# A change to a kernel

A Trainium2 kernel in Tile. Each change is traced through the code before it is run; then its result is given, and at the end why.

## The inputs

From the reference program:

~~~python
D_MODEL = 1024
BATCH = 1
SEQ = 512
DEPTH = 1
DEC_BATCH = 8
DEC_SEQ = 4
PAST_LEN = 4096
PAGE_SIZE = 128
N_HEADS = 8
HEAD_DIM = 64
ATT_WIDTH = N_HEADS * HEAD_DIM
CONV_CH = D_MODEL // 2
CONV_WIDTH = 31
FFN_HIDDEN = -(-8 * D_MODEL // (3 * 256)) * 256
PLE_DIM = 256
Q_BLOCK = 128
LN_EPS = 1e-5
SB_BIAS_INIT = -6.0
DEEPNORM_ALPHA = (2.0 * DEPTH) ** 0.25
DEEPNORM_BETA = (8.0 * DEPTH) ** -0.25
IN_SPLITS = (CONV_CH, CONV_CH, ATT_WIDTH, ATT_WIDTH, ATT_WIDTH, D_MODEL, D_MODEL)
IN_COLS = sum(IN_SPLITS)
kernel_name = 'hybrid_conformer_conv_stickbreaking_decoder_step'
_first_inputs = setup_inputs
_narrow_inputs = setup_inputs
~~~

The reference program's inputs, by name, type and shape:

~~~text
x_prompt: float32 [1, 512, 1024]
x_sample: float32 [8, 4, 1024]
p_prompt: float32 [1, 1, 512, 256]
p_sample: float32 [1, 8, 4, 256]
cache_k: float32 [1, 320, 128, 8, 64]
cache_v: float32 [1, 320, 128, 8, 64]
state_conv: float32 [1, 8, 30, 512]
page_table: int32 [8, 32]
w_in: float32 [1, 1024, 4608]
sb_bias: float32 [1, 8]
conv_w: float32 [1, 31, 512]
conv_b: float32 [1, 512]
conv_ln_g: float32 [1, 512]
conv_ln_b: float32 [1, 512]
w_conv_proj: float32 [1, 512, 1024]
w_att_proj: float32 [1, 512, 1024]
w_out: float32 [1, 1024, 1024]
ln1_g: float32 [1, 1024]
ln1_b: float32 [1, 1024]
w_ffn_up: float32 [1, 1024, 5632]
w_ffn_down: float32 [1, 2816, 1024]
w_ple_gate: float32 [1, 1024, 1024]
w_ple: float32 [1, 256, 1024]
ln2_g: float32 [1, 1024]
ln2_b: float32 [1, 1024]
~~~

## The kernel

This version passes the check below. Parts that the changes do not touch are left out, as marked.

~~~python
from contextlib import ExitStack
import numpy as np
import concourse.bass as bass
import concourse.tile as tile
from concourse import mybir
from concourse._compat import with_exitstack
F32 = mybir.dt.float32
F32R = mybir.dt.float32r
I32 = mybir.dt.int32
AF = mybir.ActivationFunctionType
ALU = mybir.AluOpType
PSUM = bass.MemoryType.PSUM
ALPHA = 2.0 ** 0.25
EPS = 1e-5
LNEXP = "natural_log_exp_and_others"
NEG = -1e30
NT = 544
HT = 272
KW = 31
NPG = 32
POOL = 320
NA = 4
EMB = (1, 1)
FA = []
for _c in range(NA):
    FA += [("wp", _w) for _w in range(2) if EMB[_w] == _c] + [("up", 2 * _c), ("up", 2 * _c + 1)]
GN = [("in", 20), ("ga", 8), ("gc", 8), ("ap", 4), ("cp", 4), ("wo", 8), ("wo2", 6),
      ("fa", len(FA)), ("fb", 2 * NA), ("up", 44 - 2 * NA), ("pg", 8), ("dn", 22)]
BASE, NU = {}, 0
for _n, _c in GN:
    BASE[_n] = NU
    NU += _c
SRC = list(range(BASE["wo2"])) + [BASE["wo"] + 5 - _i for _i in range(6)]
SRC += [BASE["wo2"] + _i for _i in range(len(FA))]
SRC += [BASE["wo2"] + FA.index(("up", _i)) for _i in range(2 * NA)]
SRC += [BASE["wo2"] + len(FA) + _i for _i in range(NU - BASE["up"])]
CW, CB, CG, CBB, L1G, L1B, L2G, L2B, SBR, SBH = 0, 124, 128, 132, 136, 144, 152, 160, 168, 169
CV = 177
ID, MK, MN, SEL = 0, 128, 256, 272
CC = 400
class At:
    def __init__(self, t):
        self.t = t
class Weave:
    def __init__(self):
        self.t = self.act = self.dve = self.pool = self.dma = 0.0
        self.ready, self.free, self.read, self.owner = {}, {}, {}, {}
        self.sides = []
    def on(self, *aps):
        return At(max(self.ready.get(a.name, 0.0) for a in aps))
    def op(self, clock, us, out, reads):
        start = max([getattr(self, clock), self.t] + [self.ready.get(a.name, 0.0) for a in reads])
        setattr(self, clock, start + us)
        self.ready[out.name] = max(self.ready.get(out.name, 0.0), start + us + LAT)
    def take(self, tag, tile, bufs=1):
        q = self.owner.setdefault(tag, [])
        q.append(tile.name)
        if len(q) > bufs:
            self.free[tile.name] = self.read.get(q.pop(0), 0.0)
    def bank(self, tag):
        return lambda: not self.owner.get(tag) or self.read.get(self.owner[tag][0], 1e9) <= self.t
    def add(self, gen, prio=0):
        self.sides.append([prio, gen, self.t, None])
        self.sides.sort(key=lambda s: s[0])
    def when(self, at, fn):
        def gen():
            yield at
            more = fn()
            if more is not None:
                yield from more
        self.add(gen(), -1)
    def step(self, s):
        try:
            r = next(s[1])
        except StopIteration:
            self.sides.remove(s)
            return
        s[2], s[3] = self.t, None
        if isinstance(r, At):
            s[2] = r.t
        elif callable(r):
            s[3] = r
        elif r is not None:
            s[2] = self.t + r
    def run(self, main):
        m = [9, main, 0.0, None]
        self.sides.append(m)
        while self.sides:
            for s in self.sides:
                if s[2] <= self.t and (s[3] is None or s[3]()):
                    self.step(s)
                    break
            else:
                nxt = [s[2] for s in self.sides if s[2] > self.t]
                nxt += [x for x in self.read.values() if x > self.t]
                nxt += [x for x in (self.act, self.dve, self.dma - DMA_AHEAD) if x > self.t]
                if not nxt:
                    raise RuntimeError("streams wait for one another")
                self.t = min(nxt) + 1e-6
class Engine:
    def __init__(self, wv, eng, clock):
        self.wv, self.eng, self.clock = wv, eng, clock
        self.table = None
    def __getattr__(self, name):
        fn = getattr(self.eng, name)
        def call(**kw):
            fn(**kw)
            out = kw["out"]
            reads = [v for k, v in kw.items() if k != "out" and hasattr(v, "space")]
            n = 1
            for d in out.shape[1:]:
                n *= d
            psum = any(a.space == PSUM for a in reads + [out])
            if self.clock == "act":
                ptr = sum(hasattr(kw.get(k), "space") for k in ("scale", "bias"))
                us = (n + (61 if psum else 112) + 56 * ptr) / 1200.0
                f = kw["func"]
                if f in (AF.Exp, AF.Ln, AF.Sigmoid) and self.table != (f == AF.Sigmoid):
                    self.table = f == AF.Sigmoid
                    us += 1.3
                reads = reads[:len(reads) - ptr]
            elif self.clock == "pool":
                us = (2 * n + 100) / 960.0
            else:
                ptr = sum(hasattr(kw.get(k), "space") for k in ("scalar", "scalar1", "scalar2", "initial"))
                if name in ("tensor_scalar", "tensor_copy") and not psum:
                    n = n / 2
                us = (n + 66 + 58 * ptr) / 960.0
            self.wv.op(self.clock, us, out, reads)
            for a in reads:
                if a.space == PSUM:
                    self.wv.read[a.name] = getattr(self.wv, self.clock) + LAT
        return call
@with_exitstack
def step_kernel(ctx: ExitStack, tc: tile.TileContext, xT, pT, kv, state, pt, W, cv, cc, yT, kT, vT, cvo):
    nc = tc.nc
    wv = Weave()
    T = nc.tensor
    V, S, G = Engine(wv, nc.vector, "dve"), Engine(wv, nc.scalar, "act"), Engine(wv, nc.gpsimd, "pool")
    con = ctx.enter_context(tc.tile_pool(name="con", bufs=1))
    big = ctx.enter_context(tc.tile_pool(name="big", bufs=1))
    ps = ctx.enter_context(tc.tile_pool(name="ps", bufs=1, space=PSUM))
    flag = set()
    on = wv.on
    def done(f):
        return lambda: f in flag
    def slot(name, shape=(128, 2, NT), dt=F32):
        return big.tile(list(shape), dt, tag="s", bufs=NSLOT, name=name)
    def tmp(name):
        return big.tile([128, NT], F32, tag="t", bufs=4, name=name)
    def gps(name="g"):
        t = ps.tile([128, 2, 512], F32, tag="g", bufs=2, name=name)
        wv.take("g", t, 2)
        return t
    def bank(tag):
        t = ps.tile([128, 512], F32, tag=tag, bufs=1, name=tag)
        wv.take(tag, t)
        return t
    def moved(ap):
        n = 4
        for d in ap.shape:
            n *= d
        wv.dma = max(wv.dma, wv.t + 1.5) + n / 0.357e6
    def load(eng, out, in_):
        eng.dma_start(out=out, in_=in_)
        moved(out)
        wv.ready[out.name] = wv.dma + 1.5
    def store(out, in_):
        nc.scalar.dma_start(out=out, in_=in_)
        moved(in_)
        wv.act = max(wv.act, wv.t) + 0.06
    def mm(us, out, lhsT, rhs, start, stop):
        T.matmul(out, lhsT=lhsT, rhs=rhs, start=start, stop=stop)
        wv.t = max(wv.t, wv.ready.get(lhsT.name, 0.0), wv.ready.get(rhs.name, 0.0), wv.free.get(out.name, 0.0)) + us
        wv.ready[out.name] = wv.t + 0.2
    def tr(out, in_):
        T.transpose(out, in_, ident)
        wv.t = max(wv.t, wv.ready.get(in_.name, 0.0), wv.free.get(out.name, 0.0)) + 0.11
        wv.ready[out.name] = wv.t + 0.2
    def halves(x):
        return x.rearrange("p (s c) -> p s c", s=2)
    def split(hi, lo, src, *then):
        n = 1
        for d in src.shape[1:]:
            n *= d
        def end(clock, us):
            return max(wv.t, wv.ready.get(src.name, 0.0), getattr(wv, clock)) + us
        near = src.space != PSUM
        if near and end("dve", (n / 2 + 66) / 960) + VBIAS < end("act", (n + 112) / 1200):
            V.tensor_copy(out=hi, in_=src)
        else:
            S.activation(out=hi, in_=src, func=AF.Copy)
        def low():
            e = G if near and end("pool", (2 * n + 100) / 960) + GBIAS < end("dve", (n + 66) / 960) else V
            e.tensor_tensor(out=lo, in0=src, in1=hi.bitcast(F32), op=ALU.subtract)
            flag.update(then)
# ... lines 197 to 206 left out
        def last():
            S.activation(out=out, in_=t, func=AF.Exp, scale=-1.0)
            flag.add(then)
            if more is not None:
                wv.when(on(out), more)
        def mid():
            V.tensor_tensor(out=t, in0=r, in1=t, op=ALU.add)
            wv.when(on(t), last)
        wv.when(on(t), mid)
    cvt = con.tile([128, CV], F32, name="cvt")
    cct = con.tile([128, CC], F32, name="cct")
    ptt = con.tile([1, 8 * NPG], I32, name="ptt")
    on_m = con.tile([128, 128], F32, name="on_m")
    qblk = con.tile([128, 8, 4, 32], F32, name="qblk")
    ks = con.tile([128, 4, 32], F32, name="ks")
    o_s = con.tile([128, 4, 2, 16], F32, name="o_s")
    sga_s = con.tile([128, 8, 32], F32, name="sga_s")
    cg_s = con.tile([128, 8, 32], F32, name="cg_s")
    anew = con.tile([128, 2, 128], F32, name="anew")
    cnew = con.tile([128, 2], F32, name="cnew")
    eps = con.tile([128, 1], F32, name="eps")
# ... lines 228 to 230 left out
    def held(u):
        return "s" if HOLD <= u < NU - 2 else "w"
    def w_load(u):
        if u in SLOTTED:
            raw[u] = slot("wq", (128, 1024))
        else:
            raw[u] = big.tile([128, 1024], F32, tag="wr", bufs=3, name="wr")
            cur["raw"] += 1
        load(nc.sync, raw[u], W[SRC[u]])
    def w_split(u):
        kind = held(u)
        if kind == "s":
            h, lo = slot("wh", (128, 1024), dt=F32R), slot("wl", (128, 1024), dt=F32R)
        else:
            h = big.tile([128, 1024], F32R, tag="wh", bufs=2, name="wh")
            lo = big.tile([128, 1024], F32R, tag="wl", bufs=2, name="wl")
            cur["w"] += 1
        hl[u] = (h, lo)
        if u not in SLOTTED:
            cur["raw"] -= 1
        split(h, lo, raw.pop(u), ("w", u))
    def loader():
        for u in range(NU):
            if u in FIRST:
                continue
            if u in SLOTTED:
                yield lambda: u * 8 <= cur["pos"] + 8 * WAHEAD
            else:
                yield lambda: u * 8 <= cur["pos"] + 32 and cur["raw"] < 3
            w_load(u)
    def splitter():
        for u in range(1, NU):
            yield lambda: u in raw and u * 8 <= cur["pos"] + 15
            if held(u) == "w":
                yield lambda: cur["w"] < 2
            yield on(raw[u])
            w_split(u)
    def weight(pos):
        h, lo = hl[pos // 8]
        i = pos % 8
        return h[:, i * 128:(i + 1) * 128], lo[:, i * 128:(i + 1) * 128]
    def used(pos):
        if pos % 8 == 7:
            u = pos // 8
            if held(u) in cur:
                cur[held(u)] -= 1
            del hl[u]
    FULL = ((0, HT), (HT, NT))
    PROMPT = ((0, 512),)
    def passes(p, cols, k, nk, w, x):
        wh, wl = w
        xh, xl = x
        for a, b, st, sp in ((wh, xh, k == 0, False), (wh, xl, False, False), (wl, xh, False, k == nk - 1)):
            for s, c0, c1 in cols:
                mm((c1 - c0) * 4.25e-4, p[:, s, :c1 - c0], a, b[:, c0:c1], st, sp)
    def products(p, cols, nk, rhs, base, last=True):
        for k in range(nk):
            pos = base + k
            cur["pos"] = max(cur["pos"], pos)
            yield lambda: ("w", pos // 8) in flag and rhs(k) is not None
            w = weight(pos)
            yield on(*w, *rhs(k))
            if k == 0:
                yield At(wv.free.get(p.name, 0.0))
            passes(p, cols, k, nk, w, rhs(k))
            del w
            if last:
                used(pos)
            yield
    def gemm(rhs, nk, out, cols=FULL):
        p = gps()
        base = cur["next"]
        cur["next"] += nk
        yield from products(p, [(s, a, b) for s, (a, b) in enumerate(cols)], nk, rhs, base)
        out.append(p)
    def norm(xs, sc, n, tag, buf, total, each, gain=None):
        acc, sq = buf[0][:, :, :n], [b[:, :, :n] for b in buf[2:]]
        mean, t = buf[1][:, 0:1, :n], buf[1][:, 1, :n]
        cuts = [(c, min(c + HT, n)) for c in range(0, n, HT)]
        yield on(total)
        for a, b in cuts:
            yield wv.bank(tag)
            p = bank(tag)
            mm((b - a) * 1.7e-3, p[:, :b - a], on_m, total[:, a:b], True, True)
            S.activation(out=mean[:, 0, a:b], in_=p[:, :b - a], func=AF.Copy, scale=sc)
        yield on(mean)
        for x in xs:
            V.tensor_tensor(out=x, in0=x, in1=mean.to_broadcast([128, 2, n]), op=ALU.subtract)
        for i, x in enumerate(xs):
            yield on(x)
            q = sq[i % len(sq)] if i else acc
            S.activation(out=q, in_=x, func=AF.Square)
            if i:
                yield on(q)
                V.tensor_tensor(out=acc, in0=acc, in1=q, op=ALU.add)
        V.tensor_tensor(out=t, in0=acc[:, 0], in1=acc[:, 1], op=ALU.add)
        yield on(t)
        y = buf[1][:, 0:1, :n]
        t_ = buf[0][:, 0, :n]
        for a, b in cuts:
            yield wv.bank(tag)
            pv = bank(tag)
            mm((b - a) * 1.7e-3, pv[:, :b - a], on_m, t[:, a:b], True, True)
            v = pv[:, :b - a]
            ya, ta = y[:, 0, a:b], t_[:, a:b]
            S.activation(out=ta, in_=v, func=AF.Ln, bias=eps[:, 0:1], scale=sc)
            S.activation(out=ya, in_=ta, func=AF.Exp, scale=-0.5)
            yield on(ya)
            V.tensor_tensor(out=ta, in0=ya, in1=ya, op=ALU.mult)
            V.scalar_tensor_tensor(out=ta, in0=v, scalar=EPS / sc, in1=ta, op0=ALU.add, op1=ALU.mult)
            V.tensor_scalar(out=ta, in0=ta, scalar1=-0.5 * sc, scalar2=1.5, op0=ALU.mult, op1=ALU.add)
            V.tensor_tensor(out=ya, in0=ya, in1=ta, op=ALU.mult)
        for i, x in enumerate(xs):
            if gain is None:
                V.tensor_tensor(out=x, in0=x, in1=y.to_broadcast([128, 2, n]), op=ALU.mult)
            else:
                for e in range(2):
                    j = gain + 2 * i + e
                    V.scalar_tensor_tensor(out=x[:, e], in0=x[:, e], scalar=cvt[:, j:j + 1], in1=y[:, 0],
                                           op0=ALU.mult, op1=ALU.mult)
                yield on(x)
            each(i)
            yield
    def norm_room():
        q = [slot("ln") for i in range(2)]
        f = [t.rearrange("p a c -> p (a c)") for t in q]
        v = [x[:, a:a + 2 * HT] for a in (0, 2 * HT) for x in f]
        return [x.rearrange("p (a c) -> p a c", a=2) for x in v]
    def chain1(zb, l):
        S.activation(out=l, in_=zb, func=AF.Abs)
        S.activation(out=l, in_=l, func=AF.Exp, scale=-1.0)
        S.activation(out=l, in_=l, func=AF.Ln, bias=1.0)
    def scan(l, p, init):
        V.tensor_tensor_scan(out=p[:, ::-1], data0=p[:, ::-1], data1=l[:, ::-1], initial=init,
                             op0=ALU.add, op1=ALU.add)
    def relu(p, zb):
        V.tensor_scalar(out=p, in0=zb, scalar1=0.0, scalar2=None, op0=ALU.max)
    def minus(zb, p):
        V.tensor_tensor(out=zb, in0=zb, in1=p, op=ALU.subtract)
    def chain3(zb):
        S.activation(out=zb, in_=zb, func=AF.Exp)
    x_hl, x_tiles = [], []
    qk = []
    v_sb = {}
    ohl = []
    kv_t = {}
    n_scan = [0]
    NCH = 32
    def prefetch():
        for c in range(NCH):
            r, n = divmod(c, 16)
            reg = {}
            for part in range(2):
                for jj in range(2):
                    yield lambda: cur["kv"] < NKV
                    cur["kv"] += 1
                    t = big.tile([128, 2, 2, 512], F32, tag="kv", bufs=NKV, name="kv")
                    for j in range(2):
                        for g in range(2):
                            yield lambda: wv.dma - wv.t < DMA_AHEAD
                            col = (4 * r + 2 * jj + j) * NPG + 30 - 2 * n + g
                            if part == 0:
                                reg[col] = nc.sync.value_load(ptt[0:1, col:col + 1], min_val=0, max_val=POOL - 1)
                            load(nc.sync, t[:, j, g, :],
                                 kv[bass.ds(reg[col], 1), :, part * 512:(part + 1) * 512].rearrange("o p c -> (o p) c"))
                    kv_t[c, part, jj] = t
                    del t
        flag.add("kv")
    def d_tiles():
        return (big.tile([128, 256], F32, tag="dz", bufs=2, name="dz"),
                big.tile([128, 256], F32, tag="dl", bufs=2, name="dl"))
    def d_sum():
        return big.tile([128, 256], F32, tag="dp", bufs=1, name="dp")
    z_t = {}
    def scores():
        for c in range(NCH):
            r = c // 16
            yield lambda: (c, 0, 1) in kv_t and c - n_scan[0] < 2
            yield on(*[kv_t[c, 0, jj] for jj in range(2)])
            yield KMARGIN
            yield wv.bank("z")
            z = bank("z")
            for m in range(4):
                for j in range(4):
                    mm(0.127, z[32 * j:32 * j + 32, :256].rearrange("p (g c) -> p g c", g=2),
                       qblk[:, 4 * r + j, m, :], kv_t[c, 0, j // 2][:, j % 2, :, m * 128:(m + 1) * 128], m == 0, m == 3)
            del kv_t[c, 0, 0], kv_t[c, 0, 1]
            cur["kv"] -= 2
            zb, l = d_tiles()
            S.activation(out=zb, in_=z[:, :256], func=AF.Identity, bias=cvt[:, SBR:SBR + 1])
            chain1(zb, l)
            z_t[c] = (zb, l)
            del zb, l
    def decode():
        yield on(qblk, ks)
        for r in range(2):
            yield wv.bank("z")
            z = bank("z")
            for m in range(4):
                for j in range(4):
                    mm(0.06, z[32 * j:32 * j + 32, :16], qblk[:, 4 * r + j, m, :],
                       ks[:, m, 16 * r:16 * r + 16], m == 0, m == 3)
            (zb, l), p = d_tiles(), d_sum()
            V.scalar_tensor_tensor(out=zb[:, :16], in0=z[:, :16], scalar=cvt[:, SBR:SBR + 1],
                                   in1=cct[:, MN:MN + 16], op0=ALU.add, op1=ALU.add)
            chain1(zb[:, :16], l[:, :16])
            yield on(l)
            relu(p[:, :16], zb[:, :16])
            scan(l[:, :16], p[:, :16], 0.0)
            minus(zb[:, :16], p[:, :16])
            yield on(zb)
            chain3(zb[:, :16])
            V.tensor_copy(out=cnew[:, r:r + 1], in_=p[:, 0:1])
            V.tensor_copy(out=anew[:, r, 112:128], in_=zb[:, :16])
            yield on(anew)
            yield wv.bank("tp")
            tp = bank("tp")
            tr(tp[:, :128], anew[:, r])
            V.tensor_copy(out=anew[:, r], in_=tp[:, :128])
        wv.add(scores(), 1)
        for r in range(2):
            carry = cnew[:, r:r + 1]
            yield wv.bank("av")
            av = bank("av")
            for n in range(16):
                c = 16 * r + n
                yield lambda: c in z_t
                zb, l = z_t.pop(c)
                yield on(l)
                p = d_sum()
                relu(p, zb)
                scan(p, l, carry)
                minus(zb, l)
                carry = l[:, 0:1]
                n_scan[0] += 1
                yield on(zb)
                chain3(zb)
                yield on(zb)
                yield 0.2
                yield wv.bank("tp")
                tp = bank("tp")
                for g in range(2):
                    tr(tp[:, g * 128:(g + 1) * 128], zb[:, g * 128:(g + 1) * 128])
                at = p
                S.activation(out=at, in_=tp[:, :256], func=AF.Copy)
                yield on(at)
                yield 0.2
                yield lambda: (c, 1, 1) in kv_t
                kvs = [kv_t.pop((c, 1, jj)) for jj in range(2)]
                yield on(*kvs)
                for g in range(2):
                    for j in range(4):
                        mm(0.235, av[32 * j:32 * j + 32, :], at[:, g * 128 + 32 * j:g * 128 + 32 * j + 32],
                           kvs[j // 2][:, j % 2, g, :], n == 0 and g == 0, False)
                del kvs, zb, l, at, p
                cur["kv"] -= 2
                yield
            yield lambda: ("vs", r) in v_sb
            for j in range(4):
                mm(0.235, av[32 * j:32 * j + 32, :], anew[:, r, 32 * j:32 * j + 32], v_sb["vs", r], False, True)
            ob = big.tile([128, 512], F32, tag="t", bufs=4, name="ob")
            S.activation(out=ob, in_=av, func=AF.Copy)
            yield on(ob)
            yield wv.bank("tp")
            tp = bank("tp")
            for m in range(4):
                mm(0.11, tp[:, m * 32:m * 32 + 32], ob[:, m * 128:(m + 1) * 128],
                   cct[:, SEL + m * 32:SEL + m * 32 + 32], True, True)
            for hh in range(2):
                V.tensor_copy(out=o_s[64 * hh:64 * hh + 64, :, r, :],
                              in_=tp[64 * hh:64 * hh + 64, :128].rearrange("p (m f c) -> p m f c", m=4, f=2)[:, :, hh, :])
        flag.add("dec")
    pa = {"live": 0, "next": 0}
    def pa_pair(idx, m, tiles):
        rows = [slice(0, 64), slice(64, 128)]
        free = wv.bank("z"), wv.bank("tp")
        yield lambda: free[0]() and free[1]()
        zs = bank("z"), bank("tp")
        seg, n = [], 0
        for i in tiles:
            w = 128 * (i + 1)
            for z, r in zip(zs, rows):
                mm(w * 1.7e-3, z[:, n:n + w], qk[m][r, 0, 128 * i:128 * i + 128], qk[m][r, 1, :w], True, True)
            seg.append((i, n, w))
            n += w
        ab = []
        for hh, z in enumerate(zs):
            h = 2 * m + hh
            a, b = slot("pa", (128, 2, 512)), tmp("pb")
            S.activation(out=a[:, 0, :n], in_=z[:, :n], func=AF.Identity, bias=cvt[:, SBH + h:SBH + h + 1])
            ab.append((a[:, 0], a[:, 1], b))
        del zs, z, a, b
        for zb, l, b in ab:
            yield on(zb)
            for i, c, w in seg:
                d = zb[:, c + w - 128:c + w]
                G.tensor_tensor(out=d, in0=d, in1=cct[:, MK:MK + 128], op=ALU.add)
        for zb, l, b in ab:
            yield on(zb)
            chain1(zb[:, :n], l[:, :n])
        for zb, l, b in ab:
            yield on(l)
            relu(b[:, :n], zb[:, :n])
            for i, c, w in seg:
                scan(l[:, c:c + w], b[:, c:c + w], 0.0)
            minus(zb[:, :n], b[:, :n])
        for zb, l, b in ab:
            yield on(zb)
            chain3(zb[:, :n])
        del b
        ab = [x[:2] for x in ab]
        yield lambda: m in v_sb and pa["next"] == idx
        for zb, l in ab:
            yield on(zb)
            yield 0.2
            yield wv.bank("tp")
            tp = bank("tp")
            for c in range(0, n, 128):
                tr(tp[:, c:c + 128], zb[:, c:c + 128])
            S.activation(out=l[:, :n], in_=tp[:, :n], func=AF.Copy)
            del tp
        yield on(*[l for zb, l in ab])
        yield 0.2
        if tiles[0] == 0:
            yield wv.bank("o")
            pa["o"] = bank("o")
        for i, c, w in seg:
            for kt in range(i + 1):
                for r, (zb, l) in zip(rows, ab):
                    mm(0.125, pa["o"][r, 128 * i:128 * i + 128], v_sb[m][:, kt * 128 + r.start:kt * 128 + r.stop],
                       l[:, c + kt * 128:c + (kt + 1) * 128], kt == 0, kt == i)
        if tiles[0] == 3:
            t = slot("ohl", (128, 2, 512), dt=F32R)
            split(t[:, 0], t[:, 1], pa["o"], ("oh", m))
            ohl.append((t[:, 0], t[:, 1]))
        pa["live"] -= 1
        pa["next"] += 1
    def prompt_attention():
        idx = 0
        for m in range(4):
            yield done(("k", m))
            for tiles in ((0, 1), (2,), (3,)):
                yield lambda: pa["live"] < PLIVE and wv.act < wv.t + 1.0
                pa["live"] += 1
                wv.add(pa_pair(idx, m, tiles), 2)
                idx += 1
                yield PSTEP
        yield lambda: pa["live"] == 0 and not any(("k", m) not in flag for m in range(4))
        qk.clear()
        for m in range(4):
# ... lines 581 to 584 left out
    def conv():
        for g in range(2):
            c2 = slot("c")
            for e in range(2):
# ... lines 589 to 595 left out
                for k in range(KW):
# ... lines 597 to 603 left out
                    if k % 2:
                        yield lambda: wv.dve < wv.t + CAHEAD
                for s in range(0, 8, 4):
                    t = tmp("cs")[:, :16 * KW].rearrange("p (s q k) -> p s q k", q=4, k=KW)
                    for q in range(4):
                        V.tensor_tensor(out=t[:, :, q], in0=us_[:, s:s + 4, q:q + KW],
                                        in1=cvt[:, CW + i * KW:CW + (i + 1) * KW].unsqueeze(1)
                                        .to_broadcast([128, 4, KW]), op=ALU.mult)
                    yield lambda: wv.dve < wv.t + CAHEAD
                    V.tensor_reduce(out=b_[:, s:s + 4], in_=t, op=ALU.add, axis=mybir.AxisListType.X)
                    del t
                V.tensor_scalar(out=b_, in0=b_, scalar1=cvt[:, CB + i:CB + i + 1], scalar2=None, op0=ALU.add)
                yield lambda: wv.dve < wv.t + CAHEAD
                del u, us_, a
                if i == 1:
                    tot = big.tile([128, NT], F32, tag="tot", bufs=1, name="tot")
# ... lines 620 to 624 left out
        def each(g):
            x = cp[g]
            for e in range(2):
                i = 2 * g + e
                V.tensor_scalar(out=x[:, e], in0=x[:, e], scalar1=cvt[:, CG + i:CG + i + 1],
                                scalar2=cvt[:, CBB + i:CBB + i + 1], op0=ALU.mult, op1=ALU.add)
# ... lines 631 to 652 left out
    def project(nk, lhs, wt, out):
# ... lines 654 to 663 left out
        a = big.tile([128, 256], F32, tag="dz", bufs=2, name="a_s")
# ... lines 665 to 672 left out
    def sample_tail():
        ws, wo = [], []
        yield done("kv")
        def fetch():
            for ww, b, nb in ((ws, "ap", 2), (wo, "wo", 4)):
                for h in range(nb):
                    yield lambda: cur["kv"] < NKV
                    cur["kv"] += 1
                    w = big.tile([128, 2, 1024], F32, tag="kv", bufs=NKV, name="wa")
                    for e in range(2):
                        load(nc.sync, w[:, e, :], W[BASE[b] + 2 * h + e])
                    ww.append(w)
                    del w
# ... lines 686 to 689 left out
        m_s = big.tile([128, 8, 32], F32, tag="dl", bufs=2, name="m_s")
        res = big.tile([128, 8, 32], F32, tag="dl", bufs=2, name="r_s")
# ... lines 692 to 710 left out
        sq = big.tile([128, 256], F32, tag="dp", bufs=1, name="sq_s")
        yst = big.tile([128, 256], F32, tag="dz", bufs=2, name="y_s")
        y, t = yst[:, :32], yst[:, 32:64]
        def tree(src):
            for n in (128, 64, 32):
                V.tensor_tensor(out=sq[:, :n], in0=src[:, :n], in1=src[:, n:2 * n], op=ALU.add)
                src = sq
        def mean():
            yield on(sq)
            yield wv.bank("av")
            p = bank("av")
            mm(0.06, p[:, :32], on_m, sq[:, :32], True, True)
            ps_.append(p[:, :32])
            yield
# ... lines 725 to 763 left out
            def low():
                for e in range(2):
                    V.scalar_tensor_tensor(out=lo[:, e, c0:c1], in0=x[:, e], scalar=bs[e],
                                           in1=h[:, e, c0:c1].bitcast(F32), op0=ALU.add, op1=ALU.subtract)
                flag.add(("x1", s, g))
            wv.when(on(h), low)
        yield from norm(xs, 1.0, c1 - c0, tag, norm_room(), tot1[0][:, c0:c1], each, L1G)
    def norms1():
        yield from norm1(0, 0, HT, "woA", "o")
        yield from norm1(1, HT, 512, "woB", "o")
        yield done("rs")
        r_t.clear()
        rr.clear()
# ... lines 777 to 793 left out
    def residual():
        x_hl.clear()
        for g in range(4):
            yield lambda: wv.dve < wv.t + CAHEAD
            h, lo = (t.bitcast(F32) for t in x_tiles[g])
            r = slot("rr")
            V.tensor_tensor(out=r, in0=h, in1=lo, op=ALU.add)
            x_tiles[g] = h = lo = None
            yield lambda: wv.dve < wv.t + CAHEAD
            V.tensor_scalar(out=r, in0=r, scalar1=ALPHA, scalar2=None, op0=ALU.mult)
            rr.append(r)
# ... lines 805 to 808 left out
    def main():
# ... lines 810 to 812 left out
        h0, l0 = (big.tile([128, 1024], F32R, tag=n, bufs=2, name=n) for n in ("wh", "wl"))
# ... lines 814 to 854 left out
        def xin(k):
            return x_hl[k] if k < len(x_hl) else None
        def glu(i, u, p, t):
            yield done(("sg", i))
            yield on(t, p)
            V.tensor_tensor(out=u[:, 30:302], in0=p[:, 0, :HT], in1=t[:, :HT], op=ALU.mult)
            V.tensor_tensor(out=u[:, 302:542], in0=p[:, 1, :240], in1=t[:, HT:512], op=ALU.mult)
            V.tensor_tensor(out=u[:, 542:814].rearrange("p (s c) -> p s c", s=8)[:, :, 30:34],
                            in0=p[:, 1, 240:HT].rearrange("p (s q) -> p s q", q=4),
                            in1=t[:, 512:544].rearrange("p (s q) -> p s q", q=4), op=ALU.mult)
            flag.add(("u", i))
            yield on(u)
            store(cvo[i], u[:, 512:814])
# ... lines 868 to 912 left out
                    def sample():
                        yield wv.bank("tp")
                        tp = bank("tp")
                        for r in range(2):
                            tr(tp[:, r * 128:(r + 1) * 128], vt[:, 400 + 16 * r:528 + 16 * r])
                        V.tensor_copy(out=vs[:, :, m * 128:(m + 1) * 128],
                                      in_=tp[:, :256].rearrange("p (r c) -> p r c", r=2))
                        if m == 3:
                            v_sb["vs", 0], v_sb["vs", 1] = vs[:, 0], vs[:, 1]
# ... lines 922 to 955 left out
            yield from gemm(lambda k: silu[k], 4, o)
            yield done(("gc", c))
            t = gate_c[c // 2][:, c % 2]
            V.tensor_tensor(out=halves(t), in0=o[0][:, :, :HT], in1=halves(t), op=ALU.mult)
            G.tensor_copy(out=cg_s[:, c], in_=t[:, 512:544])
            t = t[:, 0:512]
            V.tensor_tensor(out=t, in0=t, in1=ga[c // 2][:, c % 2, 0:512], op=ALU.add)
            h = slot("m", (128, 2, 512), dt=F32R)
            split(h[:, 0], h[:, 1], t, ("mh", c))
            m_hl.append((h[:, 0], h[:, 1]))
        silu.clear()
        yield done("rr")
        tot1.append(big.tile([128, NT], F32, tag="tot", bufs=1, name="tot1"))
        flag.add("m")
        for c in range(8):
            yield done(("mh", c))
        gate_c.clear()
        ga.clear()
        wv.add(norms1(), NPRIO)
        base = cur["next"]
        cur["next"] += 14 * 8
        for s, (c0, c1, a) in enumerate(((0, HT, 0), (256, 512, 16))):
            first = None
            for c in (range(7, -1, -1) if s else range(8)):
                b = base + (8 * c if s == 0 or c >= 6 else 64 + 8 * (5 - c))
                p = gps()
                yield from products(p, [(0, c0, c1)], 8, lambda k: m_hl[k], b, s == 1 or c < 6)
                t, d = tot1[0][:, c0 + a:c1], r_t[c][:, c0 + a:c1]
                V.tensor_tensor(out=d, in0=p[:, 0, a:c1 - c0], in1=d, op=ALU.add)
                if first is not None:
                    G.tensor_tensor(out=t, in0=t if first is True else first, in1=d, op=ALU.add)
                first = d if first is None else True
            flag.add("wo" + "AB"[s])
            if s == 0:
                p_raw = slot("p")
                load(nc.sync, p_raw.rearrange("p a c -> p (a c)"), pT[0])
        first = t = d = p = None
        m_hl.clear()
        yield on(p_raw)
        h, lo = slot("ph", dt=F32R), slot("pl", dt=F32R)
        split(h, lo, p_raw, "ph")
        ph = [(h[:, e], lo[:, e]) for e in range(2)]
        p_raw = h = lo = None
        pw, pp = [], []
        def embed(n, base):
            for c in range(len(pw), n):
                p = gps()
                yield done("ph")
                yield from products(p, [(s, a, b) for s, (a, b) in enumerate(FULL)], 2, lambda k: ph[k],
                                    base + 8 * FA.index(("wp", c // 4)) + 2 * (c % 4))
                if c % 2 == 0:
                    pp.append(slot("pw"))
                pw.append(pp[c // 2][:, c % 2])
                S.activation(out=halves(pw[c]), in_=p[:, :, :HT], func=AF.Copy)
        for g in range(4):
            yield done(("x1", 0, g))
        def xin1(k):
            return x1[k]
        hs = []
        sp = {"buf": None, "left": 0}
        def h_tile():
            part = []
            for e in range(2):
                if sp["left"] == 0:
                    if NA <= len(hs) < NA + 10:
                        sp["buf"] = big.tile([128, 3, NT], F32R, tag="kv", bufs=NKV, name="h")
                        sp["left"] = 3
                    else:
                        sp["buf"] = slot("h", dt=F32R)
                        sp["left"] = 2
                sp["left"] -= 1
                part.append(sp["buf"][:, sp["left"]])
            hs.append(tuple(part))
        def gate(pg, t):
            S.activation(out=t, in_=pg, func=AF.Sigmoid)
            wv.when(on(t), lambda: V.tensor_tensor(out=t, in0=pg, in1=t, op=ALU.mult))
        def gated(pu, t, t1, hi, lo, then):
            V.tensor_tensor(out=t, in0=pu, in1=t, op=ALU.mult)
            wv.when(on(t), lambda: split(hi, lo, t1, then))
        base = cur["next"]
        cur["next"] += 8 * (len(FA) + 2 * NA)
        for s, (c0, c1) in enumerate(FULL):
            if s:
                ph.clear()
                yield lambda: all(("x1", i, g) in flag for i in (1, 2) for g in range(4))
            for c in range(NA):
                if s == 0:
                    yield from embed(4 * sum(e <= c for e in EMB), base)
                    h_tile()
                t = tmp("sg")[:, :HT]
                for i in range(2):
                    p = gps()
                    yield from products(p, [(0, c0, c1)], 8, xin1, base + 8 * (len(FA) + 2 * c + i if s else FA.index(("up", 2 * c + i))))
                    if i == 0 and s == 0:
                        sigmoid(t, p[:, 0, :HT], t, t, ("fg", c),
                                lambda p=p, t=t: V.tensor_tensor(out=t, in0=p[:, 0, :HT], in1=t, op=ALU.mult))
                    elif i == 0:
                        gate(p[:, 0, :HT], t)
                    else:
                        if s == 0:
                            yield done(("fg", c))
                        gated(p[:, 0, :HT], t, t, hs[c][0][:, c0:c1], hs[c][1][:, c0:c1], ("h", c, s))
        p = t = None
        for c in range(NA, 22):
            o = []
            yield from gemm(xin1, 8, o)
            t = tmp("sg")
            gate(o[0][:, :, :HT], halves(t))
            o = []
            yield from gemm(xin1, 8, o)
            h_tile()
            gated(o[0][:, :, :HT], halves(t), t, *hs[c], ("h", c, 1))
        ss = []
        for c in range(8):
            o = []
            yield from gemm(xin1, 8, o)
            t = tmp("sg")
            S.activation(out=halves(t), in_=o[0][:, :, :HT], func=AF.Sigmoid)
            d = pw[c]
            xh, xl = x1[c]
            V.scalar_tensor_tensor(out=d, in0=d, scalar=1.0, in1=t, op0=ALU.mult, op1=ALU.mult)
            V.scalar_tensor_tensor(out=d, in0=xh.bitcast(F32), scalar=ALPHA, in1=d, op0=ALU.mult, op1=ALU.add)
            V.scalar_tensor_tensor(out=d, in0=xl.bitcast(F32), scalar=ALPHA, in1=d, op0=ALU.mult, op1=ALU.add)
            ss.append(d)
        x1.clear()
        nc.scalar.preload_act_table_set(LNEXP)
        tot2 = big.tile([128, NT], F32, tag="tot", bufs=1, name="tot2")
        for c in range(22):
            yield done(("h", c, 1))
        for c in range(8 - NLAST):
            o = []
            yield from gemm(lambda k: hs[k], 22, o)
            V.tensor_tensor(out=halves(ss[c]), in0=o[0][:, :, :HT], in1=halves(ss[c]), op=ALU.add)
            if c:
                V.tensor_tensor(out=tot2, in0=ss[0] if c == 1 else tot2, in1=ss[c], op=ALU.add)
        def norm2(s):
            c0 = HT * s
            xs = [r[:, :, c0:c0 + HT] for r in pp]
            def each(g):
                x = xs[g]
                for e in range(2):
                    i = 2 * g + e
                    S.activation(out=x[:, e], in_=x[:, e], func=AF.Identity, scale=cvt[:, L2G + i:L2G + i + 1],
                                 bias=cvt[:, L2B + i:L2B + i + 1])
                    nc.sync.dma_start(out=yT[i][:, c0:c0 + HT], in_=x[:, e])
            yield from norm(xs, 1.0, HT, "oz"[s], norm_room(), tot2[:, c0:c0 + HT], each)
        def evac2(i, s, p):
            x = ss[8 - NLAST + i][:, HT * s:HT * s + HT]
            V.tensor_tensor(out=x, in0=p, in1=x, op=ALU.add)
            tt = tot2[:, HT * s:HT * s + HT]
            V.tensor_tensor(out=tt, in0=tt, in1=x, op=ALU.add)
            if i == NLAST - 1:
                wv.add(norm2(s), 5)
        base = cur["next"]
        pl = [gps() for i in range(NLAST)]
        for s, cs in enumerate(FULL):
            for i in range(NLAST):
                yield from products(pl[i], [(s,) + cs], 22, lambda k: hs[k], base + 22 * i, s == 1)
                evac2(i, s, pl[i][:, s, :HT])
    with tc.manual_schedule():
        wv.run(main())
LAT = 0.2
VBIAS = 2.0
GBIAS = 2.0
DMA_AHEAD = 5.0
CAHEAD = 1
WAHEAD = 5
PSTEP = 1.0
PLIVE = 2
NSLOT = 26
NKV = 7
KMARGIN = 1.0
NPRIO = 0
NLAST = 2
HOLD = BASE["dn"] + (8 - NLAST) * 22 // 8
ORDER = [(w, m) for m in range(4) for w in "qkbav"]
FIRST = [ORDER.index((w, m)) for m in range(4) for w in "qk"]
SLOTTED = [*FIRST, *range(BASE["wo"], BASE["wo2"] + 3)]
def _units(w):
    kk, cn = w.shape[0] // 128, w.shape[1] // 128
    t = w.reshape(kk, 128, cn, 128).transpose(2, 0, 1, 3).reshape(kk * cn // 8, 8, 128, 128)
    return t.transpose(0, 2, 1, 3).reshape(kk * cn // 8, 128, 1024)
def layout(d):
    d = {k: np.asarray(v) for k, v in d.items()}
    x = np.concatenate([d["x_prompt"][0], d["x_sample"].reshape(32, 1024)], axis=0).T
    p = np.concatenate([d["p_prompt"][0, 0], d["p_sample"][0].reshape(32, 256)], axis=0).T
    xT = x.reshape(4, 2, 128, 544).transpose(0, 2, 1, 3).reshape(4, 128, 1088)
    pT = p.reshape(1, 2, 128, 544).transpose(0, 2, 1, 3).reshape(1, 128, 1088)
    kv = np.empty((POOL, 128, 1024), np.float32)
    kv[:, :, :512] = d["cache_k"][0].reshape(POOL, 128, 4, 128).transpose(0, 3, 2, 1).reshape(POOL, 128, 512)
    kv[:, :, 512:] = d["cache_v"][0].reshape(POOL, 128, 512)
    st = np.zeros((4, 128, 8, 34), np.float32)
    st[:, :, :, :30] = d["state_conv"][0].transpose(2, 0, 1).reshape(4, 128, 8, 30)
    wi = d["w_in"][0]
    ga_ = _units(wi[:, 4608 - 1024:])
    ap = _units(d["w_att_proj"][0])
    a, b = _units(wi[:, 0:512]), _units(wi[:, 512:1024])
    up = d["w_ffn_up"][0]
    ug, uu = _units(up[:, :2816]), _units(up[:, 2816:])
    q, k, v = _units(wi[:, 1024:1536]), _units(wi[:, 1536:2048]), _units(wi[:, 2048:2560])
    W = [{"q": q, "k": k, "v": v, "a": a, "b": b}[w][m:m + 1] for w, m in ORDER]
    W += [ga_, _units(wi[:, 2560:3584]), ap, _units(d["w_conv_proj"][0])]
    W += [_units(d["w_out"][0])]
    wu = {"up": np.stack([ug, uu], axis=1).reshape(44, 128, 1024), "wp": _units(d["w_ple"][0])}
    W += [wu[n][i:i + 1] for n, i in FA] + [wu["up"][2 * NA:]]
    W += [_units(d["w_ple_gate"][0]), _units(d["w_ffn_down"][0])]
    def cols(v):
        return v.reshape(-1, 128).T
    cv = np.concatenate(
        [d["conv_w"][0].T.reshape(4, 128, KW).transpose(1, 0, 2).reshape(128, 124)]
        + [cols(d[n][0]) for n in ("conv_b", "conv_ln_g", "conv_ln_b", "ln1_g", "ln1_b", "ln2_g", "ln2_b")]
        + [np.tile(np.repeat(d["sb_bias"][0], 4), 4)[:, None], np.tile(d["sb_bias"][0][None], (128, 1))], axis=1)
    cc = np.zeros((128, CC), np.float32)
    cc[:, ID:ID + 128] = np.eye(128)
    i = np.arange(128)
    cc[:, MK:MK + 128] = np.where(i[None] < i[:, None], 0.0, NEG)
    j16 = np.arange(16)
    cc[:, MN:MN + 16] = np.where((j16[None] // 4 == i[:, None] // 32) & (j16[None] % 4 < i[:, None] % 4), 0.0, NEG)
    for m in range(4):
        for hh in range(2):
            for j in range(4):
                for q in range(4):
                    cc[32 * j + 4 * (2 * m + hh) + q, SEL + m * 32 + hh * 16 + j * 4 + q] = 1.0
    return {"xT": xT, "pT": pT, "kv": kv, "state": st.reshape(4, 128, 272),
            "pt": d["page_table"].reshape(1, 256).astype(np.int32), "W": np.concatenate(W), "cv": cv, "cc": cc}
OUTS = {"yT": (8, 128, 544), "kT": (4, 128, 544), "vT": (4, 128, 544), "cvo": (4, 128, 302)}
def unlayout(r):
    def tok(a):
        t = a.reshape(-1, 544).T
        return t[:512], t[512:]
    yp, ys = tok(r["yT"])
    kp, ks = tok(r["kT"])
    vp, vs = tok(r["vT"])
    c = r["cvo"].reshape(512, 302)
    cs = c[:, 30:].reshape(512, 8, 34)[:, :, 4:].transpose(1, 2, 0)
    k = np.ascontiguousarray
    return (k(yp[None]), k(ys.reshape(8, 4, 1024)), k(kp.reshape(1, 1, 512, 8, 64)), k(vp.reshape(1, 1, 512, 8, 64)),
            k(c[:, :30].T[None, None]), k(ks.reshape(1, 8, 4, 8, 64)), k(vs.reshape(1, 8, 4, 8, 64)), k(cs[None]))
def kernel(**inputs):
    import concourse.bacc as _bacc
    from concourse.bass_utils import run_bass_kernel_spmd as _run
    nc = _bacc.Bacc("TRN2", target_bir_lowering=False, num_devices=1, dynamic_dma_scratch_size=1024)
    arrays, args = {}, []
    for name, a in layout(inputs).items():
        a = np.ascontiguousarray(a)
        arrays[f"in_{name}"] = a
        args.append(nc.dram_tensor(f"in_{name}", a.shape, mybir.dt.from_np(a.dtype), kind="ExternalInput").ap())
    for name, shape in OUTS.items():
        args.append(nc.dram_tensor(f"out_{name}", shape, F32, kind="ExternalOutput").ap())
    with tile.TileContext(nc) as tc:
        step_kernel(tc, *args)
    r = _run(nc, [arrays], core_ids=[0])
    return unlayout({n: r.results[0][f"out_{n}"] for n in OUTS})
~~~

## The check

Each version is built for the chip and then run in the instruction-level simulator with its race detector on. The run must end, and the outputs must be finite and agree with the reference within bounds. A version can fail by a data race, a semaphore race, a deadlock, NaN or inf, wrong values, a read of memory that it has not written, or a refusal by the build. The simulator fills memory that was never written with NaN and refuses most reads of bytes that still belong to an earlier tile. Tile gives a tile its slot at its first write; tiles of one tag take their slots in the order in which the code first writes them, while other ready work may be reordered; a deadlock over slots is found when the kernel is built.

## Change 1, to the kernel above

~~~diff
--- before.py
+++ after.py
@@ -19,7 +19,7 @@
 KW = 31
 NPG = 32
 POOL = 320
-NA = 4
+NA = 3
 EMB = (1, 1)
 FA = []
 for _c in range(NA):
@@ -1118,7 +1118,7 @@
 VBIAS = 2.0
 GBIAS = 2.0
 DMA_AHEAD = 5.0
-CAHEAD = 1
+CAHEAD = 1.5
 WAHEAD = 5
 PSTEP = 1.0
 PLIVE = 2
~~~

### Trace

1. The diff, in order.
 - `NA = 4` becomes `NA = 3`. This alters `FA`, `GN`, `BASE`, `NU`, `SRC`, `HOLD`, the two-half feed-forward loop, and which tag `h_tile` uses ("s" or "kv").
 - `CAHEAD = 1` becomes `1.5`. This alters when generators that test `wv.dve < wv.t + CAHEAD` may emit. It names no tile, bank or index.

2. Unit table. With `EMB = (1, 1)`, FA is up0, up1, wp0, wp1, up2, up3, up4, up5, so its length is 8 (10 before). BASE: in 0, ga 20, gc 28, ap 36, cp 40, wo 44, wo2 52, fa 58, fb 66, up 72, pg 110, dn 118, with NU 140. The "up" count is 44 - 6 = 38.

3. Does SRC still point at the right rows? W has 52 units before FA, then 8 FA, `wu["up"][2 * NA:]` = 38, pg 8 and dn 22: 128 rows. The last SRC entry is 52 + 8 + (140 - 72) - 1 = 127, in bounds. The fb entries are 52 + `FA.index(("up", i))` for i 0..5, and all six exist. `layout` builds from the same FA, so rows match.

4. Are units consumed in position order? At s=0, c=0 takes FA 0 and 1. At c=1, `embed(4 * sum(e <= c for e in EMB), base)` gives 8, so chunks 0..7 read FA units 2 and 3, two blocks each; positions ending in 7 call `used`. Then come FA 4, 5, and c=2 takes 6, 7. At s=1 the base is 8 * (8 + 2c + i), units 8..13. `cur["next"] += 8 * (8 + 6)` ends at unit 72, the "up" base. The loop `range(NA, 22)` makes 19 * 2 = 38 gemms, ending at 110. Gate and down follow aligned.

5. Is the held range still right? `HOLD` = 118 + 132//8 = 134, so "s" holds 134..137, four units and eight slots; the old range 136..139 also held four. The last two down columns start at dn position 132, inside unit 134. SLOTTED is `FIRST` and 44..54, unchanged.

6. `h_tile` by hand. Calls 0..2 take 6 parts from 3 "s" slots, leaving `left` 0. Calls 3..12 need 20 parts; with 3 per "kv" buffer that is 7 buffers and one part left. NKV is 7. Call 13 takes the leftover and opens an "s" slot; calls 13..21 need 18 parts, 17 from 9 slots. Total 3 + 9 = 12 slots; before it was 4 + 8 = 12. A buffer is 3 * 544 = 1632 words, under the kv tile's 2048.

7. Could an h buffer take a kv slot before `sample_tail` has finished with it, given that `h_tile` does not count `cur["kv"]`? The first kv h tile is created at c=3, after the s=1 pass. That pass begins with `yield lambda: all(("x1", i, g) in flag for i in (1, 2) ...)`. Index 2 appears to be the sample columns, whose setter is left out. The gate stands before every kv h tile at either NA.

8. Slot pressure while norm1 runs: phase A holds three h slots where it held four, beside the same x1, ph, pw and "ln" tiles. At the end: pw 4, h 12, held weights 8, one norm room 2 = 26 = NSLOT, the same as before.

9. Every h half written? `gated` writes columns c0:c1 for both halves when c < 3 and the full 544 columns for c from 3. `done(("h", c, 1))` for all 22 precedes the down gemms; for c < 3 the half-0 writes are emitted before the down gemms too, and Tile's own dependencies then cover them.

10. Can `more` in `sigmoid` be emitted after the split that needs it? `more` is timed at `on(out)`; `gated` multiplies the same t, starting no sooner than that readiness, and its split waits on the later `on(t)`. The two multiplications commute, so emission order between them is harmless.

11. `run` includes `self.dve` among its wake times, so the test is tried again; in the same state of the clocks `wv.dve < wv.t + 1.5` holds wherever `wv.dve < wv.t + 1` does, so it opens no later. It decides only how much DVE work is queued ahead; Tile orders the accesses. `tmp` (4 buffers) and slot tiles in `conv` are still taken at the same places. Parts of `conv`, `residual` and `sigmoid` are left out. An altered interleave could rearrange slot order, and no printed line turns it into a cycle.

12. Forecast: indices, row counts and slot totals agree after the change. The riskiest new access is the first kv-tag h tile at c=3, closed by the x1 flag wait of step 7. The remaining risk is a slot cycle from the shifted interleave. A pass is expected.

Verdict before the run: it passes the check (chance of passing: 82 in 100).

### Result

The version deadlocked.

~~~text
DeadlockException: Deadlock detected!
Tile dl_5969 (needed by I-5971, InstActivation from kernel.py::107) is waiting for a slot of tag 'dl' (without tag= or offset=, a tile's tag is its name) of pool 'big' (bufs=2); all of that tag's slots are held by dl_5518, dl_5765.
Tile g_6136 (needed by I-6137, InstMatmult from kernel.py::173) is waiting for a slot of tag 'g' (without tag= or offset=, a tile's tag is its name) of pool 'ps' (bufs=2); all of that tag's slots are held by g_5915, g_6115.
Tile wr_6116 (needed by I-6117, InstDMACopy from kernel.py::165) is waiting for a slot of tag 'wr' (without tag= or offset=, a tile's tag is its name) of pool 'big' (bufs=3); all of that tag's slots are held by wr_5668, wr_5744, wr_5916.
If the tiles on a line above must be live at the same time, raise bufs= for their tag or give some of them another tag.
  line 1205, in kernel: with tile.TileContext(nc) as tc:
~~~

## Trying a fix

I-5971 is the first `chain1` write of `dl_5969` in `scores()`; `dl_5518` and `dl_5765` belong to the two chunks before. `c - n_scan[0] < 2` admits chunk c once chunk c-2 is scanned, but `carry = l[:, 0:1]` makes scan c-1 read that chunk's `l` too. Its release can thus follow I-5971 in program order. ACT stands there; likely a DVE instruction ahead of scan c-1 needs a later ACT result, which closes the cycle. The `g_6136` and `wr_6116` lines are then likely queues stalled behind it. `CAHEAD = 1.5`, regrouping DVE work, likely exposed the order. A repair must emit scan c-1 before chunk c. Gating there also puts the transposes that release the `dz` tile first; copying the carry alone would not.

~~~diff
--- before.py
+++ after.py
@@ -406,5 +406,5 @@
         for c in range(NCH):
             r = c // 16
-            yield lambda: (c, 0, 1) in kv_t and c - n_scan[0] < 2
+            yield lambda: (c, 0, 1) in kv_t and c <= n_scan[0]
             yield on(*[kv_t[c, 0, jj] for jj in range(2)])
             yield KMARGIN
~~~

Chunk c now follows scan c-1, hence the last reader of `l` and the transposes of `zb` from chunk c-2; both slot releases lie earlier in program order. Chunk 0 starts at count 0 and each scan admits one successor, so the streams still progress. No tile is added and both changed constants stay. The risk is that later `scores()` work shifts the interleave onto another slot cycle, perhaps in left-out lines; a pass is more likely. Chance of passing: 73 in 100.

The patched version passed the check.

The run confirms that the tighter gate removes this deadlock and hides no second one; the patched version was not run on a chip. It does not show which DVE instruction closed the cycle, or that `CAHEAD` exposed it: both were inferred, that instruction may stand in the left-out lines, and neither constant was run alone. The try's "must" was too strong: copying the carry out of `l`, or a third `dl` slot if there is room, would also end the wait for this `dl` slot, though neither was run. The patch cures the fault and gives up emitting the `z` products of chunk c before scan c-1.

## Why change 1 failed

The rule is from the code: two `dl` slots, and a carry that outlives its own scan, so a gate that admits a further `l` before the next chunk's scan is emitted leaves that claim waiting for a later instruction. The wait becomes a deadlock when something that this scan needs is queued behind the claim. The first passing kernel also has `< 2`; only its emission order protected it.

On a chip. The build stops while the instructions are being ordered, so no program exists and nothing reaches a chip.

The trace in hindsight. Step 11 went wrong, and step 12 rested on it. It said "An altered interleave could rearrange slot order, and no printed line turns it into a cycle", after looking only at `tmp` and the slot tiles of `conv`. No step visited `scores()`, `d_tiles()` or the chunk loop of `decode()`, all printed.

Counting live `l` tiles under `c - n_scan[0] < 2` gives three against `bufs=2`. `n_scan[0] += 1` comes directly after `carry = l[:, 0:1]`, while the next `scan(p, l, carry)` lies several yields later, past the products on `av`. The modelled clock, the generators' gates and their priorities decide what is emitted in that gap, and `CAHEAD` is the margin of some gates that the same `Weave` tests. The patched version keeps both edits and passes, so neither had to be undone.

The counts in steps 2 to 6 hold: FA 8, NU 140, HOLD 134, twelve "s" slots for h. They do not concern the `dl` tag.

To carry over. When a change can shift a hand-woven emission order, by a pacing constant or by the work that is woven, count the live tiles of each small tag at every generator's gate, a carry read by the next trip included. A gate that lets one tile more than `bufs` be claimed is safe only while neither the reader that releases a slot nor anything that it needs is queued behind the claim; here that rested on the emission order of that version.
